# A change to a kernel

A Trainium2 kernel in raw Bass. Each change is traced through the code before it is run; then its result is given, and at the end why.

## The inputs

From the reference program:

~~~python
D_MODEL = 1024
BATCH = 1
SEQ = 512
DEPTH = 2
CHUNK = 64
SB_HEADS = 4
SB_HEAD_DIM = 64
SB_BLOCK = 128
GDN_HEADS = 4
GDN_HEAD_DIM = 128
GDN_CONV = 4
SC_WIDTH = 256
SC_CONV = 3
D_FF = 2816
PLE_DIM = 256
LN_EPS = 1e-5
NORM_EPS = 1e-6
ALPHA = (2 * DEPTH) ** 0.25
BETA = (8 * DEPTH) ** -0.25
SB_WIDTH = SB_HEADS * SB_HEAD_DIM
GDN_WIDTH = GDN_HEADS * GDN_HEAD_DIM
MIX_WIDTH = SB_WIDTH + GDN_WIDTH + SC_WIDTH
OFF_SB = 3 * SB_WIDTH
OFF_GDN_QKV = OFF_SB + 3 * GDN_WIDTH
OFF_GDN_Z = OFF_GDN_QKV + GDN_WIDTH
OFF_GDN_A = OFF_GDN_Z + GDN_HEADS
OFF_GDN_B = OFF_GDN_A + GDN_HEADS
IN_COLS = OFF_GDN_B + 3 * SC_WIDTH
HEAD_DIM = 128
N_MEM_TOK = 256
MEM_HEADS = 4
MEM_W = MEM_HEADS * HEAD_DIM
A_GROUPS = ((128, 1), (512, 4), (2048, 16))
N_A_GROUPS = len(A_GROUPS)
A_HEADS = 8
A_W = A_HEADS * HEAD_DIM
B_Q_HEADS = 8
B_KV_HEADS = 2
B_GROUP = B_Q_HEADS // B_KV_HEADS
B_W = B_Q_HEADS * HEAD_DIM
B_KV_W = B_KV_HEADS * HEAD_DIM
MIX_W = A_W
BRANCH_W = MIX_W + MEM_W
def setup_inputs(seed=0):
    out = dict(first_inputs(seed))
    for name, value in second_inputs(seed + 1).items():
        if name != "x":
            out[name + "_2"] = value
    return out
def setup_inputs(seed=0):
    import zlib
    import numpy as np
    out = dict(_drawn_inputs(seed))
    spreads = {}
    factors = {'gdn_norm_w': 8.0,
     'ple_b_gate': 8.0,
     'norm_g_2': 8.0,
     'mem_norm_g_2': 8.0,
     'mem_qn_g_2': 8.0,
     'mem_kn_g_2': 8.0,
     'qn_a_2': 8.0,
     'kn_a_2': 8.0,
     'qn_b_2': 8.0,
     'kn_b_2': 8.0}
    for name, (base, spread) in spreads.items():
        noise = np.random.default_rng([zlib.crc32(name.encode()), seed]).standard_normal(out[name].shape)
        drawn = base * np.exp(spread * noise) if base else spread * noise
        out[name] = __import__('jax').numpy.asarray(drawn.astype(out[name].dtype))
    for name, factor in factors.items():
        out[name] = (out[name] * factor).astype(out[name].dtype)
    return out
~~~

## The kernel

This version passes the check below. Parts that the changes do not touch are left out, as marked.

~~~python
from collections import namedtuple
from contextlib import ExitStack, contextmanager
import numpy as np
import concourse.bass as bass
from concourse import mybir
P = 128
S = 512
D = 1024
DC = D // P
DEPTH = 2
FF = 2816
FFC = FF // P
# ... lines 13 to 17 left out
NT = S // P
RING = 4
UNIT = 1024
MIX_TILES = 28
N_MEM = 256
# ... lines 23 to 50 left out
M_ONES, M_IDENT, M_UPPER, M_SUFFIX, M_DIAG, M_CAUSAL, M_LEVEL = range(7)
# ... lines 52 to 56 left out
class Link:
# ... lines 58 to 64 left out
    def loop(self, first, count, step):
        with self.eng.Fori(first, first + count) as i:
# ... lines 67 to 70 left out
            done = self.n
        self.n = start + count * step
        self.check = (base, done)
def unit_bases():
    at, u = {}, 0
# ... lines 76 to 85 left out
BASE = unit_bases()
def build(nc, T):
    g = Chip()
    with ExitStack() as ctx:
        at = [(nc.sbuf_base + 31) // 32 * 32]
# ... lines 91 to 97 left out
        g.raw, _ = place("raw", (P, RING, UNIT), F32)
        g.wh, _ = place("w_hi", (P, RING, UNIT), F32R)
        g.wl, _ = place("w_lo", (P, RING, UNIT), F32R)
        g.Y, _ = place("Y", (P, DC, S), F32)
        g.XH, _ = place("x_hi", (P, DC, S), F32R)
        g.XL, _ = place("x_lo", (P, DC, S), F32R)
        g.T, _ = place("T", (P, 7, S), F32)
        g.vec, _ = place("vec", (P, N_VEC), F32)
# ... lines 106 to 111 left out
        end = at[0]
# ... lines 113 to 136 left out
        g.PT_ = over("ple_p", (P, 2, S), F32, 0)
# ... lines 138 to 140 left out
        g.VV = over("v_tok", (P, 3, 4, S), F32, 0)
# ... lines 142 to 144 left out
        g.ROPE = over("rope", (P, 2, S), F32, 78)
        g.RS = over("rstd", (P, 2, S), F32, 82)
        g.MT = over("mem_tmp", (P, 4, N_MEM), F32, 82)
        g.TR = over("rope_partner", (P, S), F32, 86)
        g.OH = over("o_hi", (P, 12, S), F32R, 0)
        g.OL = over("o_lo", (P, 12, S), F32R, 24)
        g.MEM = over("mem", (P, DC, N_MEM), F32, 48)
        g.MH = over("mem_hi", (P, DC, N_MEM), F32R, 56)
        g.ML = over("mem_lo", (P, DC, N_MEM), F32R, 64)
        g.MK = over("mem_k", (P, 4, N_MEM), F32, 48)
        g.MV = over("mem_v", (P, 2, S), F32, 52)
        g.MQ = over("mem_q", (P, 4, S), F32, 56)
        g.G = over("gate", (P, 12, S), F32, 24)
        g.BV = over("b_v", (P, 4, 256), F32, 0)
        g.BK = over("b_k", (P, 2, S), F32, 4)
# ... lines 160 to 166 stand in the diff
            sbvt_done sbv_copied z_mm zs_done ln_done sp_done suf_done arg_done att_done sbo_done
            mixsrc_done mixhi_done mixlo_done qksq_done ss_done ssr_done qkn_done
# ... lines 169 to 175 stand in the diff
        g.raw_landed = [ctx.enter_context(nc.semaphore(f"raw_landed{i}")) for i in range(RING)]
        block = ctx.enter_context(nc.Block())
        block.sync(lambda sp: sync_program(nc, sp, g, T))
        block.gpsimd(lambda pool: pool_program(nc, pool, g, T))
        block.scalar(lambda act: act_program(nc, act, g, T))
        block.vector(lambda dve: dve_program(nc, dve, g, T))
        block.tensor(lambda pe: pe_program(nc, pe, g, T))
# ... lines 183 to 189 stand in the diff
def memory_rest(i, groups):
    u0, r0 = BASE["AB"][i], R_MEM[i]
    ops = [Sum(r0, N_MEM), Sum(r0 + 1, N_MEM)]
    for t in range(2, 4):
        ops += [Unit("mem_k", u0 + 4 + t, t, r0 + t, None), Sum(r0 + t, N_MEM)]
    for t in range(4):
        mid = groups.pop(0) if t >= 2 and groups else None
        ops.append(Unit("mem_q", u0 + 8 + t, t, r0 + 4 + t, mid))
        if t >= 1 and groups:
            ops.append(groups.pop(0))
        ops.append(Sum(r0 + 4 + t, S))
    return ops
def plan_a():
    groups = [Group(0, 16, k) for k in range(18)]
    ops = memory_rest(0, [])
    u = BASE["A"] + U_MEM
# ... lines 206 to 212 stand in the diff
            if groups:
                ops.append(groups.pop(0))
        for hd in range(4):
            for t in range(6):
                r = R_A + 24 * half + 6 * hd + t
                ops.append(Unit("a_qk", u, t, r, None))
                u += 1
                if groups and (hd == 0 or t in (1, 2, 4, 5)):
                    ops.append(groups.pop(0))
                ops.append(Sum(r, S))
            if hd == 0:
                groups = [Group(E_A + 16 * half, 16, k) for k in range(18)]
# ... lines 225 to 230 left out
def plan_b():
    groups = [Group(E_MEM[1], 48, k) for k in range(50)]
# ... lines 233 to 238 left out
    for t in range(8):
        mid = groups.pop(0) if t in (0, 3, 5, 7) else None
        ops += [Unit("b_q", u + 4 + t, t, R_B + 2 + t, mid), groups.pop(0), Sum(R_B + 2 + t, S)]
    for t in range(12):
        mid = groups.pop(0) if groups else None
        ops.append(Unit("gate", u + 12 + t, t, None, mid))
        if groups:
            ops.append(groups.pop(0))
    return ops + groups
def between(ops):
    out, held = [], []
    for op in ops:
# ... lines 251 to 259 stand in the diff
            out.append(op)
    return out + held
GATES_BEFORE, EARLY = 8, 5
PLANS = (between(plan_a()), between(plan_b()))
def att_kind(e):
    if E_A <= e < E_MEM[1]:
        return "a", (e - E_A) // 4, e % 4
    return ("b", (e - E_B) // 4, e % 4) if e >= E_B else ("mem", e % 48 // 4, e % 4)
ATT_WIDTH = {"mem": N_MEM, "a": 768, "b": S}
def classes(x):
# ... lines 270 to 275 stand in the diff
        return g.MK[:, t, :] if t < 4 else g.MQ[:, t - 4, :]
    if r < R_MEM[1]:
        return g.QR[:, (r - R_A) // 6 % 2, (r - R_A) % 6, :]
    return g.BK[:, r - R_B, :] if r < R_B + 2 else g.BQ[:, r - R_B - 2, :]
# ... lines 280 to 282 left out
V_QKN, V_DECAY, V_TURN = 20, 23, 25
OUT_BANK = (5, 6, 7, 4)
# ... lines 285 to 291 left out
SB_OFF = (0, 512, 1024, 896)
# ... lines 293 to 301 left out
HALVES = (slice(0, HALF), slice(HALF, S))
# ... lines 303 to 316 left out
def summed(n, j, half=0):
    return SUM_AT[n] + j + 1 + (half if j in late(n) else 0)
def squared(n, j, half=0):
# ... lines 320 to 338 left out
X_PARTS = (HALVES, (slice(0, S),))
# ... lines 340 to 357 left out
def sync_program(nc, sp, g, T):
    s = g.s
    w = T["weights"]
    def load(k, u, wait):
        src = w[u, :, :]
# ... lines 363 to 371 left out
    with sp.Fori(1, N_UNITS // RING) as i:
        for k in range(RING):
            src = w[bass.ds(sp.snap(i * RING + k), 1), :, :].rearrange("a p n -> p (a n)")
# ... lines 375 to 382 left out
def pool_program(nc, pool, g, T):
# ... lines 384 to 401 left out
    at = 0
    for m in range(DEPTH):
        for n in range(NT):
            low_many(at, BASE[f"mix{m}"] + V_DECAY + 1 + n + RING + 1)
            at = BASE[f"mix{m}"] + V_DECAY + 1 + n + RING + 1
# ... lines 407 to 412 left out
def act_program(nc, act, g, T):
    s, ps, flat = g.s, g.ps, g.flat
    link = Link(act, s.act_link)
    fn = nc.scalar.activation
    eps_ffn, eps_ln, eps_rms, one = (g.small[:, 15, k:k + 1] for k in range(4))
    def vec(name, k, n=1):
        return g.vec[:, VEC[name][0] + k:VEC[name][0] + k + n]
    def log_exp_tables():
        act.preload_act_table_set("natural_log_exp_and_others")
    def hi(u0, i=0):
# ... lines 423 to 439 left out
    def square(n, j, half=None):
        cols = slice(0, S) if half is None else HALVES[half]
# ... lines 442 to 448 left out
    def inv_sqrt(out, src, scale, eps, sem):
        link(fn(out, src, ACT.Ln, scale=scale, bias=eps))
        fn(out, out, ACT.Exp, scale=-0.5).then_inc(sem, 1)
    def mean_square(n, half):
        act.wait_ge(s.stat_done, stat(n, half, 1))
        total, _ = norm_bank(g, n, half)
        fn(g.T[:, 0, HALVES[half]], total, ACT.Square, scale=1.0 / D).then_inc(s.mean_sq, 1)
    def deviation(n, half, eps):
        act.wait_ge(s.var_done, 2 * n + half + 1)
        _, rstd = norm_bank(g, n, half)
        log = g.T[:, 5, HALVES[half]]
        link(fn(log, g.T[:, 6, HALVES[half]], ACT.Ln, bias=eps))
        act.wait_ge(s.centre_done, by_half(n, half, 1))
        fn(rstd, log, ACT.Exp, scale=-0.5).then_inc(s.std_done, 1)
    def x_rstd(i, part):
        total, rstd, _ = rms_bank(g, i, part)
        log = g.T[:, 5, X_PARTS[i][part]]
        act.wait_ge(s.rsum_done, rsum(i, part, DC - 1))
        link(fn(log, total, ACT.Ln, scale=1.0 / D, bias=eps_rms))
        fn(rstd, log, ACT.Exp, scale=-0.5).then_inc(s.std_done, 1)
    def norm(n, eps, units, gates=None, middle=None):
# ... lines 470 to 487 left out
        for half in range(2):
            cols = HALVES[half]
            for j in range(DC):
                z, shift = norm_slot(g, n, j), vec("ln_b", 8 * n + j)
                act.wait_ge(s.norm_done, by_half(n, half, j))
                if n == 7:
                    if j >= 5:
                        act.wait_ge(s.rsum_done, rsum(0, half, j - 5))
                    fn(rms_square(g, 0, half, j), z, ACT.Square, bias=shift).then_inc(s.rsq_done, 1)
                else:
                    fn(g.XH[:, j, cols], z, ACT.Identity, bias=shift).then_inc(s.xhi_done, 1)
                fn(g.Y[:, j, cols], z, ACT.Identity, bias=shift).then_inc(s.x_done, 1)
# ... lines 500 to 527 left out
    def ffn(c, n):
        u0, v0 = BASE[f"in{c}"], BASE[f"out{c}"]
        act.preload_act_table(ACT.Silu)
        with act.Fori(0, FFC // 2) as i:
            for k in range(2):
                act.wait_ge(s.unit_done, i * 4 + (u0 + 2 * k + 1))
# ... lines 534 to 547 left out
        hi(w0 + 4)
        hi(w0 + 5)
        for j in range(4):
            square(n, j)
        for k in range(2, 8):
            hi(w0 + k + 4)
            if k == 4:
                square(n, 4)
        square(n, 5)
# ... lines 557 to 567 stand in the diff
    def mixer(m):
        u0 = BASE[f"mix{m}"]
        for v in range(29):
            if v == 28:
                act.wait_ge(s.unit_done, u0 + 29)
# ... lines 573 to 584 left out
            if v == V_DECAY - 1:
                act.wait_ge(s.gcol_done, m + 1)
                fn(g.small[:, 7, :], g.small[:, 5, :], ACT.Exp).then_inc(s.egc_done, 1)
            if V_DECAY <= v < V_DECAY + NT:
                n = v - V_DECAY
                act.wait_ge(s.gb_mm, 4 * m + n + 1)
                fn(g.EG[:, n, :], ps[:, 0, :], ACT.Exp).then_inc(s.eg_done, 1)
                act.wait_ge(s.dec_in, 4 * m + n + 1)
                link(fn(g.T[:, 4, :], g.T[:, 4, :], ACT.Exp))
                fn(g.T[:, 5, :], g.T[:, 5, :], ACT.Exp).then_inc(s.dec_out, 1)
            if v >= V_TURN:
# ... lines 596 to 600 left out
                for h in range(HEADS):
                    ins = fn(g.KD[:, n, h * P:(h + 1) * P], ps[:, 6, h * P:(h + 1) * P], ACT.Copy,
                             scale=g.small[:, 6, 4 * n + h:4 * n + h + 1])
# ... lines 604 to 614 left out
            if h is not None:
# ... lines 616 to 621 left out
                fn(sp, sp, ACT.Ln, bias=one).then_inc(s.ln_done, 1)
            h = sb_head(v, 2)
            if h is not None:
                act.wait_ge(s.arg_done, 4 * m + h + 1)
                fn(g.ZS[:, h % 2, :], g.ZS[:, h % 2, :], ACT.Exp).then_inc(s.att_done, 1)
            if v == V_GATES:
# ... lines 628 to 632 left out
                fn(g.small[:, 8, 0:4], vec("a_log", 4 * m, 4), ACT.Exp).then_inc(s.gates_out, 1)
# ... lines 634 to 647 left out
        for e in range(m * (STEPS - NT), (m + 1) * (STEPS - NT)):
# ... lines 649 to 653 left out
            for h in range(2):
                at = slice(64 * h, 64 * h + 64)
                fn(g.XS[at, j % 2, :, at], x[at, :, at], ACT.Copy).then_inc(s.xcopy_done, 1)
# ... lines 657 to 666 left out
        for n in range(NT + 2):
# ... lines 668 to 681 left out
            if n >= 2:
                cols = slice((n - 2) * P, (n - 1) * P)
                act.wait_ge(s.mixsrc_done, 6 * m + 2 + n - 1)
                fn(g.XH[:, 2:6, cols], g.CV[:, 0:4, cols], ACT.Copy).then_inc(s.mixhi_done, 1)
        n, v0 = mixer_norm(m), BASE[f"mixout{m}"]
        for j in range(early(n)):
            hi(v0 + j + 4)
            square(n, j)
# ... lines 690 to 696 stand in the diff
        act.preload_act_table(ACT.Sigmoid)
        for j in range(early(n)):
            if j == 4:
                hi(u0 + 9)
            act.wait_ge(s.unit_done, max(gate_unit(u0, j), u0 + PROJ_UNIT[j // 4]) + 1)
# ... lines 702 to 706 left out
            fn(g.T[:, 4 + j % 2, :], ps[:, j % 4, :], ACT.Sigmoid, bias=vec("ple_b", 8 * l + j))\
                .then_inc(s.sig_done, 1)
            hi(u0 + 5 + j + j // 4)
# ... lines 710 to 715 stand in the diff
                memory_split(0)
                act.preload_act_table(ACT.Sigmoid)
        log_exp_tables()
        def gate(j, half):
# ... lines 720 to 723 left out
            else:
                act.wait_ge(s.unit_done, gate_unit(u0, j) + 1)
            link(fn(out, ps[:, LATE_BANK[3][j, half], 0:HALF], ACT.Exp, scale=-1.0,
                    bias=g.small[:, 12, 8 * l + j:8 * l + j + 1]))
            link(fn(out, out, ACT.Ln, bias=one))
            fn(out, out, ACT.Exp, scale=-1.0).then_inc(s.sig_done, 1)
# ... lines 730 to 744 stand in the diff
        if 1 <= k <= n:
            e = e0 + k - 1
            width = ATT_WIDTH[att_kind(e)[0]]
# ... lines 748 to 750 left out
            fn(flat_t[:, 2560:2560 + width], flat[:, 6 * S:6 * S + width], ACT.Copy).then_inc(s.ptc_done, 1)
        if k < n:
            e = e0 + k
            kind, _, _ = att_kind(e)
            width = ATT_WIDTH[kind]
# ... lines 756 to 759 left out
            src = buf if kind == "a" else ps[:, 4 + e % 2, 0:width]
# ... lines 761 to 767 left out
    def memory_split(i):
        act.wait_ge(s.mem_stat, i + 1)
        inv_sqrt(g.MT[:, 3, :], ps[:, (1, 0)[i], 0:N_MEM], 1.0 / D, eps_rms, s.mem_std)
        for j in range(DC):
            act.wait_ge(s.mem_rms, 8 * i + j + 1)
            fn(g.MH[:, j, :], g.MT[:, 1 + j % 2, :], ACT.Copy).then_inc(s.memhi_done, 1)
    def memory(i):
        u0 = BASE["AB"][i]
        def split(part, after):
            _, _, slots = rms_bank(g, i, part)
            for j in range(DC):
                act.wait_ge(s.rms_done, rsq(i, part, j))
                fn(g.XH[:, j, X_PARTS[i][part]], slots[j % 2], ACT.Copy).then_inc(s.xhi_done, 1)
# ... lines 781 to 819 left out
    def attend(i):
        def item(op):
            if isinstance(op, Group):
                group(op)
            else:
                qk_rstd(op.r, op.width)
        for op in PLANS[i]:
            if not isinstance(op, Unit):
                item(op)
# ... lines 829 to 834 stand in the diff
                    if op.t == 0:
                        act.wait_ge(s.qk_done, (R_MEM[1], R_B + 10)[i])
                    fn(g.G[:, op.t, :], ps[:, op.t % 2, :], ACT.Copy).then_inc(s.gate_done, 1)
                    if i == 0 and op.t == GATES_BEFORE:
# ... lines 839 to 845 stand in the diff
        if i == 1:
            act.preload_act_table(ACT.Silu)
        for t in range(0 if i else EARLY, 13):
            finish(i, t)
            if t >= 6 and t % 2 == 0:
                hi(u0 + t // 2 - 3 + 4)
        if i == 0:
            act.wait_ge(s.olo_done, 12)
            act.dma_start(g.MEM[:, :, :], T["mem_t"]).then_inc(s.arena_landed, 16)
            act.dma_start(g.ROPE[:, :, :], T["rope_b"]).then_inc(s.arena_landed, 16)
        for v in range(4, 12):
            if i == 0 and v == 6:
                act.wait_ge(s.arena_landed, 16 * ARENA_LANDED[1])
# ... lines 859 to 866 left out
    act.wait_ge(s.x_landed, 16)
    for j in range(DC):
        fn(g.XH[:, j, :], g.Y[:, j, :], ACT.Copy).then_inc(s.xhi_done, 1)
    for k in range(1, RING):
        hi(k)
    act.wait_ge(s.consts_done, 3)
# ... lines 873 to 881 left out
def dve_program(nc, dve, g, T):
    s, ps, flat = g.s, g.ps, g.flat
    link = Link(dve, s.dve_link)
    v = nc.vector
    ones, ident, upper = g.mat[:, M_ONES, :], g.mat[:, M_IDENT, :], g.mat[:, M_UPPER, :]
    def vec(name, k, n=1):
        return g.vec[:, VEC[name][0] + k:VEC[name][0] + k + n]
# ... lines 889 to 896 left out
    def add_up(acc, sq, j, sem, count):
        if j == 0:
            v.tensor_copy(acc, sq).then_inc(sem, 1)
        else:
            v.tensor_tensor(acc, acc, sq, ALU.add).then_inc(sem, 1)
        dve.wait_ge(sem, count)
    def sum_y(n, j, half=None):
        cols = slice(0, S) if half is None else HALVES[half]
# ... lines 905 to 909 left out
    def sum_sq(n, j, half=None):
        cols = slice(0, S) if half is None else HALVES[half]
# ... lines 912 to 916 left out
    def norm(n, write, middle=None):
# ... lines 918 to 935 left out
        def centre(half, j):
            if j < DC:
                total, _ = norm_bank(g, n, half)
# ... lines 939 to 941 left out
        def scaled(half, j):
            _, rstd = norm_bank(g, n, half)
# ... lines 944 to 959 left out
        for half in range(2):
# ... lines 961 to 973 left out
    def ffn(c, n):
# ... lines 975 to 998 left out
        def write(j, half=None):
            cols = slice(0, S) if half is None else HALVES[half]
            src, ready = (ps[:, j, :], s.y_done) if half is None else \
# ... lines 1002 to 1023 left out
    def mixer(m):
# ... lines 1025 to 1062 left out
        def coupling(j):
            lev = j // NT
            mask, src, out = g.mat[:, M_LEVEL + lev, :], g.M[:, j % NT, :], g.C[:, j % 2, :]
# ... lines 1066 to 1099 left out
        for w in range(29):
# ... lines 1101 to 1104 left out
            src = ps[:, mix_bank(w), :]
# ... lines 1106 to 1224 left out
        def write(j, half=None):
            cols = slice(0, S) if half is None else HALVES[half]
            src, ready = (ps[:, OUT_BANK[j % 4], :], s.y_done) if half is None else \
# ... lines 1228 to 1236 left out
        def write_late(j, half):
            if half == 0:
                dve.wait_ge(s.late_mm, 2 * n + j - 5)
            else:
                dve.wait_ge(s.unit_done, v0 + j + 1)
            write(j, half)
        norm(n, write_late)
    def ple(l):
        n = 4 * l + 3
        for k in range(2):
            dve.wait_ge(s.ph_done, 2 * l + k + 1)
            v.tensor_tensor(g.PL[:, k, :], g.PT_[:, k, :], g.PH[:, k, :], ALU.subtract).then_inc(s.pl_done, 1)
        def write(j, half=None):
# ... lines 1250 to 1252 left out
            v.scalar_tensor_tensor(out=g.Y[:, j, cols], in0=g.Y[:, j, cols], scalar=ALPHA, in1=g.T[:, 6, cols],
                                   op0=ALU.mult, op1=ALU.add).then_inc(s.y_done if half is None else s.ylate_done, 1)
# ... lines 1255 to 1280 left out
    def rms(src, gain, hi, lo, temp, rstd, cols, sem, k0, sem_hi, hi0, sem_lo, lo0):
        def rest(j):
            dve.wait_ge(sem_hi, hi0 + j + 1)
            v.tensor_tensor(lo[:, j, cols], temp[j % 2], hi[:, j, cols], ALU.subtract).then_inc(sem_lo, 1)
# ... lines 1285 to 1296 left out
    def memory_norm(i):
        dve.wait_ge(s.mem_std, i + 1)
        rms(g.MEM, ("mem_g", 8 * i), g.MH, g.ML, [g.MT[:, 1, :], g.MT[:, 2, :]], g.MT[:, 3, :], slice(0, N_MEM),
            s.mem_rms, 8 * i, s.memhi_done, 8 * i, s.memlo_done, 8 * i)
# ... lines 1301 to 1324 stand in the diff
        if kind == "a":
            return g.O[:, hd, c * P:(c + 1) * P]
        return g.O[:, hd + (8 if kind == "mem" else 0), c * P:(c + 1) * P]
    def group(op):
        e0, n, k = op
        e = e0 + k
        if k < n:
            kind, _, c = att_kind(e)
            width = ATT_WIDTH[kind]
# ... lines 1334 to 1340 left out
            else:
                v.tensor_reduce(nb, ps[:, 4 + e % 2, 0:width], AX.X, ALU.max, negate=True).then_inc(s.smax_done, 1)
# ... lines 1343 to 1350 left out
    def memory_raw(i):
        dve.wait_ge(s.unit_done, BASE["AB"][i] + 2)
        for t in range(2):
            v.tensor_copy(g.MK[:, t, :], key_out(g, i, t)).then_inc(s.qraw_done, 1)
    def x_norm(i, part):
        cols = X_PARTS[i][part]
        _, rstd, slots = rms_bank(g, i, part)
        def low(j):
            dve.wait_ge(s.xhi_done, X_SPLIT + rsq(i, part, j))
            v.tensor_tensor(g.XL[:, j, cols], slots[j % 2], g.XH[:, j, cols], ALU.subtract).then_inc(s.xlo_done, 1)
# ... lines 1361 to 1371 left out
    def memory_values(i):
        dve.wait_ge(s.unit_done, BASE["AB"][i] + 6)
        for t in range(2):
            v.tensor_copy(g.MV[:, t, :], ps[:, VALUE_BANK[i][t], :]).then_inc(s.vcopy_done, 1)
    def memory(i):
# ... lines 1377 to 1379 left out
            x_norm(0, 1)
        else:
# ... lines 1382 to 1397 stand in the diff
            if t == 0:
                dve.wait_ge(s.o_done, N_TILES_ATT[i])
            v.tensor_tensor(g.O[:, t, :], g.O[:, t, :], g.G[:, t, :], ALU.mult).then_inc(s.gout_done, 1)
        if t >= 1:
# ... lines 1402 to 1431 stand in the diff
                    if isinstance(mid, Sum):
                        item(mid)
# ... lines 1434 to 1436 left out
    def tail(i):
# ... lines 1438 to 1440 left out
        for half in range(2):
# ... lines 1442 to 1446 left out
            dve.wait_ge(s.unit_done, u0 + 6 * half + 6)
            for j in range(4 * half, 4 * half + 4):
                v.tensor_tensor(g.Y[:, j, :], g.Y[:, j, :], ps[:, j, :], ALU.add).then_inc(s.y_done, 1)
    v.memset(g.small[:, 15, 0:1], 4 * LN_EPS).then_inc(s.gated_done, 1)
    v.memset(g.small[:, 15, 1:2], LN_EPS).then_inc(s.consts_done, 1)
    v.memset(g.small[:, 15, 2:3], EPS).then_inc(s.consts_done, 1)
    v.memset(g.small[:, 15, 3:4], 1.0).then_inc(s.consts_done, 1)
    dve.wait_ge(s.x_landed, 16)
    for j in range(DC):
        dve.wait_ge(s.xhi_done, j + 1)
        v.tensor_tensor(g.XL[:, j, :], g.Y[:, j, :], g.XH[:, j, :], ALU.subtract).then_inc(s.xlo_done, 1)
    dve.wait_ge(s.const_landed, 32)
    for name in ("mem_q", "qn_a", "qn_b"):
        q = g.vec[:, VEC[name][0]:VEC[name][0] + VEC[name][1]]
        v.tensor_scalar(q, q, SCALE, None, ALU.mult).then_inc(s.consts_done, 1)
    v.tensor_scalar(g.small[:, 12, :], g.vec[:, VEC["ple_b"][0]:VEC["ple_b"][0] + 16], -1.0, None, ALU.mult)\
        .then_inc(s.consts_done, 1)
# ... lines 1464 to 1472 left out
def pe_program(nc, pe, g, T):
    s, ps, flat = g.s, g.ps, g.flat
    mm = nc.tensor.matmul
    ones, ident = g.mat[:, M_ONES, :], g.mat[:, M_IDENT, :]
    def weight(u):
        return g.wh[:, u % RING, :], g.wl[:, u % RING, :]
    def tile(u0, i, out, xh, xl, mid=(), joins=None):
        wh, wl = weight(u0)
        pe.wait_ge(s.lo_ready, i * RING + (u0 + 1))
        for kc in range(DC):
# ... lines 1483 to 1493 left out
        ins.then_inc(s.unit_done, 1)
    def split_tiles(q, u0, outs):
        def part(half, tiles, last):
            cols = HALVES[half]
            for kc in range(DC):
                pe.wait_ge(s.xhi_done, x_split(q, half, kc))
                c = slice(kc * P, (kc + 1) * P)
                for t in tiles:
                    wh, wl = weight(u0 + t)
# ... lines 1503 to 1505 left out
                for t in tiles:
                    wh, _ = weight(u0 + t)
# ... lines 1508 to 1517 left out
    def first_tiles(q, u0, outs):
# ... lines 1519 to 1522 left out
        for kc in range(DC):
            pe.wait_ge(s.xhi_done, 8 * q + kc + 1)
            c = slice(kc * P, (kc + 1) * P)
            for t, out in enumerate(outs):
                wh, wl = weight(u0 + t)
# ... lines 1528 to 1530 left out
            for t, out in enumerate(outs):
                wh, _ = weight(u0 + t)
# ... lines 1533 to 1535 left out
    def out_phase(v0, chunks, hi, lo, ready, halves=2):
        per = chunks // 2
        for half in range(halves):
            u0 = v0 + per * half
            def unit(k, i, first, last):
                u = u0 + k
                wh, wl = weight(u)
                pe.wait_ge(s.lo_ready, i * RING + (u + 1))
                ready(k, half, i)
                for kk in range(2):
                    if isinstance(i, int):
                        xh, xl = hi[:, 2 * k + kk, :], lo[:, 2 * k + kk, :]
                    else:
                        at = bass.ds(i * 8 + (2 * k + kk), 1)
# ... lines 1550 to 1568 left out
    def half_tile(out, u, half, ready):
        wh, wl = weight(u)
        cols = HALVES[half]
        if half == 0:
            pe.wait_ge(s.lo_ready, u + 1)
        for kc in range(DC):
# ... lines 1575 to 1579 left out
    def out_tiles(u0, n):
        def block(q, out, cols):
            kc, u = q % FFC, u0 + q // DC
            wh, wl = weight(u)
# ... lines 1584 to 1604 left out
    def stats(n, half):
        cols = HALVES[half]
        total, squares = norm_bank(g, n, half)
# ... lines 1608 to 1631 left out
    def ffn(c, n):
        u0, v0 = BASE[f"in{c}"], BASE[f"out{c}"]
        done = 3 if c else 1
        banks = (0, 2, 1, 3)
# ... lines 1636 to 1662 left out
    def mixer(m):
        u0 = BASE[f"mix{m}"]
        first_tiles(mixer_norm(m), u0, [ps[:, b, :] for b in range(3)])
        for v in range(3, 29):
# ... lines 1667 to 1677 left out
            if v == V_VT:
                pe.wait_ge(s.proj_evac, 29 * m + V_CONV)
                pe.wait_ge(s.gates_in, m + 1)
                for c in range(NT):
                    for t in range(2):
                        at = 6 * S + c * 256 + t * P
# ... lines 1684 to 1695 left out
            if h is not None:
                pe.wait_ge(s.sp_done, 4 * m + h + 1)
                for c in range(NT):
                    for c2 in range(c, NT):
                        at = SB_OFF[c] + (c2 - c) * P
# ... lines 1701 to 1793 left out
        def out_chunk(t, kc, first=False, last=False):
            wh, wl = weight(v0 + t)
# ... lines 1796 to 1844 left out
        for kc in range(2, 6):
            for t in range(3):
                ins = out_chunk(t, kc, last=kc == 5)
                if kc == 5:
                    ins.then_inc(s.unit_done, 1)
# ... lines 1850 to 1859 left out
    def ple(l):
        n, u0 = 4 * l + 3, BASE[f"ple{l}"]
        def projection(half):
            u = u0 + PROJ_UNIT[half]
            wh, wl = weight(u)
            pe.wait_ge(s.lo_ready, u + 1)
# ... lines 1866 to 1871 left out
            ins.then_inc(s.unit_done, 1)
# ... lines 1873 to 1884 left out
        tile(gate_unit(u0, 5), 0, ps[:, 1, :], g.XH, g.XL)
        for j in late(n):
            half_tile(ps[:, LATE_BANK[3][j, 0], 0:HALF], gate_unit(u0, j), 0, s.late_mm)
        pe.wait_ge(s.y_done, y_early(n, 5))
# ... lines 1889 to 1911 stand in the diff
    def scores(e):
        kind, hd, c = att_kind(e)
        if kind == "a":
            qk = g.QR[:, hd % 2, :, :]
            return [(qk[:, 0, natural[c]], qk[:, 1, :], 0, S),
                    (qk[:, 2, natural[c]], qk[:, 3, natural[c]], S, P),
                    (qk[:, 4, natural[c]], qk[:, 5, natural[c]], S + P, P)]
# ... lines 1919 to 1922 left out
        kind, hd, c = att_kind(e)
# ... lines 1924 to 1929 left out
    def group(op):
        e0, n, k = op
        if 1 <= k <= n:
# ... lines 1933 to 1938 left out
            at = 1024 + 768 * (e % 2)
# ... lines 1940 to 1943 left out
        if k >= 2:
            e = e0 + k - 2
            kind, hd, _ = att_kind(e)
            pe.wait_ge(s.vcopy_done, V_A + 12 * (hd // 4 + 1) if kind == "a" else
# ... lines 1948 to 1959 left out
        if k < n:
            e = e0 + k
            kind, hd, _ = att_kind(e)
            pe.wait_ge(s.qk_done, R_A + 6 * (hd + 1) if kind == "a" else
# ... lines 1964 to 1972 left out
    def memory(i):
# ... lines 1974 to 1978 left out
        pe.wait_ge(s.memlo_done, 8 * i + 8)
        if i == 0:
# ... lines 1981 to 1992 left out
            pe.wait_ge(s.qraw_done, 2)
# ... lines 1994 to 2003 left out
    def item(op):
        if isinstance(op, Group):
            group(op)
        else:
# ... lines 2008 to 2014 stand in the diff
            if isinstance(op, Unit) and op.kind == "mem_q" and op.t == 0:
                pe.wait_ge(s.xlo_done, X_SPLIT + 8 * (i + 2))
            if isinstance(op, Unit) and op.kind in ("mem_k", "mem_q") and op.t == (3, 0)[i]:
                pe.wait_ge(s.vcopy_done, V_MEM[i] + 2)
            if not isinstance(op, Unit):
# ... lines 2020 to 2035 stand in the diff
                    pe.wait_ge(s.gate_done, 12 * i + op.t - 1)
# ... lines 2037 to 2045 stand in the diff
                    tile(op.u, 0, ps[:, op.r % 2, :], g.XH, g.XL, op.mid)
    def tail(i):
# ... lines 2048 to 2070 left out
def weight_moving(w, width):
    n, kk = w.shape[1] // width, UNIT // width
    return w.reshape(DC // kk, kk, P, n, width).transpose(3, 0, 2, 1, 4).reshape(n * DC // kk, P, UNIT)
def weight_stream(x):
    parts = []
    for l in range(DEPTH):
        for half in range(2):
# ... lines 2078 to 2083 left out
            if half == 0:
# ... lines 2085 to 2089 left out
                order = np.concatenate([w[:, 0:2304], sc, w[:, 2304:2816]], axis=1)
# ... lines 2091 to 2103 left out
    for half in range(2):
        for grp in range(3):
            at = 6 * a_w + grp * a_w + half * 512
            parts.append(weight_moving(w[:, at:at + 512], S))
        for hd in range(4 * half, 4 * half + 4):
            for grp in range(3):
                for part in range(2):
                    at = part * 3 * a_w + grp * a_w + hd * P
# ... lines 2112 to 2117 left out
    return np.concatenate(parts, axis=0)
# ... lines 2119 to 2128 left out
    return np.concatenate([sep[n] for n in VEC], axis=1)
# ... lines 2130 to 2143 left out
def window_masks():
    i = np.arange(P)[:, None]
    out = np.zeros((P, NT, 768), np.float32)
    for c in range(NT):
        out[:, c, 0:S] = np.where(abs(c + 4 * i - CLASS_ORDER[None]) <= 64, 0, MASKED)
    j = np.arange(P)[None]
    out[:, :, S:S + P] = np.where(abs(i - j) <= 64, 0, MASKED)[:, None]
    out[:, :, S + P:] = np.where((i - j) % 4 == 0, 0, MASKED)[:, None]
    return out.astype(mybir.dt.np(BF16))
def rotations():
    def angles(pos, dim, theta):
        inv = np.float32(theta) ** (-np.arange(0, dim, 2, dtype=np.float32) / np.float32(dim))
# ... lines 2156 to 2165 stand in the diff
    import concourse.bacc as _bacc
    from concourse.bass_utils import run_bass_kernel_spmd as _run
    x = {k: np.asarray(v) for k, v in inputs.items()}
    rope_a, rope_b = rotations()
    arrays = {
        "weights": weight_stream(x),
        "x_t": feature_major(x["x"][0]),
        "p_t": np.stack([feature_major(x["p"][0, 0]), feature_major(x["p"][1, 0][CLASS_ORDER])], axis=1),
# ... lines 2174 to 2183 left out
    T = {k: nc.dram_tensor("in_" + k, a.shape, mybir.dt.from_np(a.dtype), kind="ExternalInput").ap()
         for k, a in arrays.items()}
# ... lines 2186 to 2191 left out
~~~

## The check

Each version is built for the chip and then run in the instruction-level simulator with its race detector on. The run must end, and the outputs must be finite and agree with the reference within bounds. A version can fail by a data race, a semaphore race, a deadlock, NaN or inf, wrong values, a read of memory that it has not written, or a refusal by the build. The simulator fills memory that was never written with NaN and refuses most reads of bytes that still belong to an earlier tile.

## Change 1, to the kernel above

~~~diff
--- before.py
+++ after.py
@@ -160,7 +160,7 @@
         g.BQ = over("b_q", (P, 8, S), F32, 8)
         g.ps = ctx.enter_context(nc.psum_tensor("ps", [P, 8, S], F32))
         g.flat = g.ps[:, :, :].rearrange("p b n -> p (b n)")
-        names = """x_landed const_landed arena_landed hi_ready lo_ready unit_done consts_done
+        names = """x_landed const_landed arena_landed ple_landed hi_ready lo_ready unit_done consts_done
             silu_done gated_done hhi_done hlo_done y_done ylate_done late_mm ysum_done sq_done sqsum_done stat_done
             var_done std_done centre_done norm_done x_done xhi_done xlo_done mean_sq rsq_done rsum_done xsum_done mem_sq mem_sum mem_stat mem_std mem_rms dve_link act_link out_landed
             ph_done pl_done sig_done proj_evac cvs_done z_done
@@ -169,7 +169,7 @@
             ab_t gates_in gates_out g_done gcol_mm gcol_done ug_done gb_mm eg_done kd_in so_done egc_done
             xzero_done ea_done dec_in dec_out kk_mm m_done kt_done kd_done vt_done vb_done c_done xmat_done xcopy_done ymat_done turn_done dcopy_done
             e_done qdec_done ks_done r_done vn_mm vn_done o_mm o_copied ds_mm s_done osq_done oss_mm osr_done
-            memhi_done memlo_done qraw_done qsq_done qss_mm qrs_done qk_done vcopy_done
+            value_mm rope_read memhi_done memlo_done qraw_done qsq_done qss_mm qrs_done qk_done vcopy_done
             s_mm smax_done p_done pn_done pt_mm ptc_done o_mm2 o_done gate_done silu_g_done gout_done ohi_done olo_done proj_copied
             sort_in sort_out rms_done""".split()
         g.s = namedtuple("Semaphores", names)(*(ctx.enter_context(nc.semaphore(n)) for n in names))
@@ -183,7 +183,7 @@
 Unit = namedtuple("Unit", "kind u t r mid")
 Sum = namedtuple("Sum", "r width")
 Group = namedtuple("Group", "e0 n k")
-R_MEM, E_MEM, ARENA_LANDED = (0, 56), (0, 48), (5, 7)
+R_MEM, E_MEM, ARENA_LANDED = (0, 56), (0, 48), (3, 5)
 R_A, E_A, R_B, E_B = 8, 16, 64, 64
 V_MEM, V_A, V_B = (0, 26), 2, 28
 N_TILES_ATT = (48, 96)
@@ -206,7 +206,7 @@
     for half in range(2):
         for t in range(12):
             mid = None
-            if half and t in (0, 1, 3) and groups:
+            if half and t in (1, 2, 3) and groups:
                 mid = groups.pop(0)
             ops.append(Unit("a_v", u, 12 * half + t, None, mid))
             u += 1
@@ -251,9 +251,6 @@
         if isinstance(op, Sum):
             held.append(op)
         elif isinstance(op, Unit):
-            if op.kind in ("a_v", "b_v"):
-                out += held
-                held = []
             out.append(op._replace(mid=tuple(held) + ((op.mid,) if op.mid else ())))
             held = []
         else:
@@ -270,6 +267,10 @@
     return x.rearrange("p (i c) -> p c i", c=NT)
 def rows_of(x):
     return x.rearrange("p (c i) -> p c i", c=NT)
+def roped(r):
+    return R_A <= r < R_MEM[1] or r >= R_B
+def rms_of(g, r, width):
+    return g.RS[:, r % 2, 0:width] if width == N_MEM else g.ps[:, 2, :]
 def normed(g, r):
     if r in range(R_MEM[0], R_MEM[0] + 8) or r in range(R_MEM[1], R_MEM[1] + 8):
         t = r % 8
@@ -557,11 +558,11 @@
         square(n, 6)
         def arena():
             act.wait_ge(s.unit_done, v0 + FFC)
-            act.dma_start(g.PT_[:, :, :], T["p_t"][:, c // 2, :, :]).then_inc(s.arena_landed, 16)
+            act.dma_start(g.PT_[:, :, :], T["p_t"][:, c // 2, :, :]).then_inc(s.ple_landed, 16)
             if c == 3:
                 act.dma_start(g.MEM[:, :, :], T["mem_t"]).then_inc(s.arena_landed, 16)
                 act.dma_start(g.MASK[:, :, :], T["masks"]).then_inc(s.arena_landed, 16)
-                act.dma_start(g.ROPE[0:32, :, :], T["rope_a"]).then_inc(s.arena_landed, 16)
+                act.dma_start(g.ROPE[:, :, :], T["rope_a"]).then_inc(s.arena_landed, 16)
         norm(n, eps_ffn, [w0 + 12, w0 + 13, w0 + 14], None, arena if c % 2 else None)
     def mix_hi(m, k, chunk, src):
         fn(g.XH[:, chunk, :], src, ACT.Copy).then_inc(s.mixhi_done, 1)
@@ -690,7 +691,7 @@
         norm(n, eps_ln, [v0 + 10, v0 + 11])
     def ple(l):
         n, u0 = 4 * l + 3, BASE[f"ple{l}"]
-        act.wait_ge(s.arena_landed, (16, 80)[l])
+        act.wait_ge(s.ple_landed, 16 * (l + 1))
         for k in range(2):
             fn(g.PH[:, k, :], g.PT_[:, k, :], ACT.Copy).then_inc(s.ph_done, 1)
         hi(u0 + 4)
@@ -710,6 +711,7 @@
             if j >= 1:
                 square(n, j - 1)
             if l == 1 and j == 2:
+                act.wait_ge(s.arena_landed, 16 * ARENA_LANDED[0])
                 memory_squares(0)
             if l == 1 and j == 3:
                 log_exp_tables()
@@ -730,15 +732,21 @@
         act.wait_ge(s.consts_done, 7)
         norm(n, eps_ln, [u0 + 12, u0 + 13] + ([u0 + 14, u0 + 15] if l else []), gate)
     def qk_square(r, src, width=S):
-        act.wait_ge(s.qraw_done, r + 1)
+        if roped(r):
+            act.wait_ge(s.rope_read, r + 1 - (R_A if r < R_MEM[1] else R_A + 8))
+            src = ps[:, r % 2, :]
+        else:
+            act.wait_ge(s.qraw_done, r + 1)
         if r >= 2:
             act.wait_ge(s.qss_mm, r - 1)
         fn(g.T[:, r % 2, 0:width], src, ACT.Square).then_inc(s.qsq_done, 1)
     def qk_rstd(r, width=S):
+        log = g.RS[:, r % 2, 0:width]
         act.wait_ge(s.qss_mm, r + 1)
-        if r >= 2:
+        if width == N_MEM and r >= 2:
             act.wait_ge(s.qk_done, r - 1)
-        inv_sqrt(g.RS[:, r % 2, 0:width], ps[:, 2, 0:width], 1.0 / P, eps_rms, s.qrs_done)
+        link(fn(log, ps[:, 2, 0:width], ACT.Ln, scale=1.0 / P, bias=eps_rms))
+        fn(rms_of(g, r, width), log, ACT.Exp, scale=-0.5).then_inc(s.qrs_done, 1)
     flat_t = g.T[:, :, :].rearrange("p a b -> p (a b)")
     def group(op):
         e0, n, k = op
@@ -829,6 +837,8 @@
             else:
                 for mid in op.mid:
                     item(mid)
+                if op.r is not None and roped(op.r):
+                    qk_square(op.r, None)
                 hi(op.u + 4)
                 if op.kind == "gate":
                     act.wait_ge(s.unit_done, op.u + 1)
@@ -839,7 +849,7 @@
                         act.preload_act_table(ACT.Silu)
                         for t in range(EARLY):
                             finish(i, t)
-                elif op.r is not None:
+                elif op.r is not None and not roped(op.r):
                     qk_square(op.r, normed(g, op.r), N_MEM if op.kind == "mem_k" else S)
     def tail(i):
         u0 = BASE["AB"][i] + (U_A, U_B)[i] - 12
@@ -1301,24 +1311,44 @@
     def qk_raw(r, u, out, bank, width=S):
         dve.wait_ge(s.unit_done, u + 1)
         v.tensor_copy(out, ps[:, bank, 0:width]).then_inc(s.qraw_done, 1)
-    def qk_apply(r, x, gain, width=S, rope=None):
+    def qk_gain(r):
+        if r % 56 < 8:
+            return vec("mem_k" if r % 56 < 4 else "mem_q", r // 56)
+        if r < R_MEM[1]:
+            t = (r - R_A) % 6
+            return vec("kn_a" if t % 2 else "qn_a", t // 2)
+        return vec("kn_b" if r < R_B + 2 else "qn_b", 0)
+    def qk_rope(r, u):
+        x, gain, raw = normed(g, r), qk_gain(r), ps[:, r % 2, :]
+        cos, sin = g.ROPE[:, 0, :], g.ROPE[:, 1, :]
+        dve.wait_ge(s.consts_done, 7)
+        dve.wait_ge(s.unit_done, u + 1)
+        v.scalar_tensor_tensor(out=x, in0=raw, scalar=gain, in1=cos, op0=ALU.mult, op1=ALU.mult)
+        if r < R_MEM[1]:
+            n, partner = 32, ps[0:32, 3, :]
+            ins = v.scalar_tensor_tensor(out=g.TR[0:32, :], in0=raw[0:32, :], scalar=gain[0:32], in1=sin[0:32, :],
+                                         op0=ALU.mult, op1=ALU.mult)
+        else:
+            n, partner = P, ps[:, 3, :]
+            v.scalar_tensor_tensor(out=partner[0:64, :], in0=raw[64:128, :], scalar=gain[64:128], in1=sin[64:128, :],
+                                   op0=ALU.mult, op1=ALU.mult)
+            ins = v.scalar_tensor_tensor(out=partner[64:128, :], in0=raw[0:64, :], scalar=gain[0:64],
+                                         in1=sin[0:64, :], op0=ALU.mult, op1=ALU.mult)
+        ins.then_inc(s.rope_read, 1)
+        dve.wait_ge(s.rope_read, r + 1 - (R_A if r < R_MEM[1] else R_A + 8))
+        if r < R_MEM[1]:
+            link(v.stream_shuffle(partner, g.TR[0:32, :], [(i + 16) % 32 for i in range(32)]))
+        v.tensor_tensor(x[0:n, :], x[0:n, :], partner, ALU.add).then_inc(s.qraw_done, 1)
+    def qk_apply(r, width):
+        x, rstd = normed(g, r), rms_of(g, r, width)
         dve.wait_ge(s.qrs_done, r + 1)
         dve.wait_ge(s.consts_done, 7)
-        ins = v.scalar_tensor_tensor(out=x, in0=x, scalar=gain, in1=g.RS[:, r % 2, 0:width], op0=ALU.mult,
-                                     op1=ALU.mult)
-        if rope is not None:
-            link(ins)
-            n = rope
-            swap = g.TR[0:n, :]
-            if n == 32:
-                link(v.stream_shuffle(swap, x[0:32, :], [(i + 16) % 32 for i in range(32)]))
-            else:
-                v.tensor_copy(g.TR[0:64, :], x[64:128, :])
-                link(v.tensor_copy(g.TR[64:128, :], x[0:64, :]))
-            link(v.tensor_tensor(swap, swap, g.ROPE[0:n, 1, :], ALU.mult))
-            link(v.tensor_tensor(x[0:n, :], x[0:n, :], g.ROPE[0:n, 0, :], ALU.mult))
-            ins = v.tensor_tensor(x[0:n, :], x[0:n, :], swap, ALU.add)
-        ins.then_inc(s.qk_done, 1)
+        dve.wait_ge(s.qraw_done, r + 1)
+        if roped(r):
+            v.tensor_tensor(x, x, rstd, ALU.mult).then_inc(s.qk_done, 1)
+        else:
+            v.scalar_tensor_tensor(out=x, in0=x, scalar=qk_gain(r), in1=rstd, op0=ALU.mult, op1=ALU.mult)\
+                .then_inc(s.qk_done, 1)
     flat_t = g.T[:, :, :].rearrange("p a b -> p (a b)")
     def out_of(e):
         kind, hd, c = att_kind(e)
@@ -1382,16 +1412,6 @@
             memory_raw(1)
             x_norm(1, 0)
             memory_values(1)
-    def norm_tile(r, width):
-        x = normed(g, r)
-        if r % 56 < 8:
-            i = r // 56
-            qk_apply(r, x, vec("mem_k" if width == N_MEM else "mem_q", i), width)
-        elif r < R_MEM[1]:
-            t = (r - R_A) % 6
-            qk_apply(r, x, vec("kn_a" if t % 2 else "qn_a", t // 2), rope=32)
-        else:
-            qk_apply(r, x, vec("kn_b" if r < R_B + 2 else "qn_b", 0), rope=P)
     def finish(i, t):
         if t < 12:
             dve.wait_ge(s.silu_g_done, 12 * i + t + 1)
@@ -1402,30 +1422,41 @@
             dve.wait_ge(s.ohi_done, 12 * i + t)
             v.tensor_tensor(g.OL[:, t - 1, :], g.O[:, t - 1, :], g.OH[:, t - 1, :], ALU.subtract)\
                 .then_inc(s.olo_done, 1)
+    def value_copy(op, c):
+        done = 3 * (op.t // 4 if op.kind == "a_v" else 6)
+        if c < NT - 1:
+            dve.wait_ge(s.value_mm, done + c + 1)
+        else:
+            dve.wait_ge(s.unit_done, op.u + 1)
+        out, src = (g.VV[:, op.t % 12 // 4, c, :], ps[:, c, :]) if op.kind == "a_v" else \
+            (g.BV[:, c, :], ps[:, c, 0:256])
+        v.tensor_copy(out, src).then_inc(s.vcopy_done, 1)
     def attend(i):
         dve.wait_ge(s.arena_landed, 16 * ARENA_LANDED[i])
         def item(op):
             if isinstance(op, Group):
                 group(op)
             else:
-                norm_tile(op.r, op.width)
+                qk_apply(op.r, op.width)
         for op in PLANS[i]:
             if not isinstance(op, Unit):
                 item(op)
             else:
+                ends = (op.kind, op.t) == ("b_v", 1) or op.kind == "a_v" and op.t % 4 == 3
+                if ends:
+                    first = 0 if (op.kind, op.t) == ("a_v", 15) else 2
+                    for c in range(first):
+                        value_copy(op, c)
                 for mid in op.mid:
                     if isinstance(mid, Group):
                         item(mid)
-                if op.kind == "a_v" and op.t % 4 == 3:
-                    dve.wait_ge(s.unit_done, op.u + 1)
-                    if op.t == 15:
+                if ends:
+                    if not first:
                         dve.wait_ge(s.o_mm2, E_A + 16)
-                    for c in range(NT):
-                        v.tensor_copy(g.VV[:, op.t % 12 // 4, c, :], ps[:, c, :]).then_inc(s.vcopy_done, 1)
-                elif op.kind == "b_v" and op.t == 1:
-                    dve.wait_ge(s.unit_done, op.u + 1)
-                    for c in range(NT):
-                        v.tensor_copy(g.BV[:, c, :], ps[:, c, 0:256]).then_inc(s.vcopy_done, 1)
+                    for c in range(first, NT):
+                        value_copy(op, c)
+                elif op.r is not None and roped(op.r):
+                    qk_rope(op.r, op.u)
                 elif op.r is not None:
                     qk_raw(op.r, op.u, normed(g, op.r), op.r % 2, N_MEM if op.kind == "mem_k" else S)
                 for mid in op.mid:
@@ -1889,23 +1920,31 @@
         half_tile(ps[:, LATE_BANK[3][6, 1], 0:HALF], gate_unit(u0, 6), 1, s.unit_done)
         stats(n, 0)
         half_tile(ps[:, LATE_BANK[3][7, 1], 0:HALF], gate_unit(u0, 7), 1, s.unit_done)
-    def value_unit(u, v, kks, width, hi, lo, cols, banks, mid=(), freed=None):
+    def value_unit(u, v, kks, width, hi, lo, cols, banks, mid=(), freed=None, after=None):
         wh, wl = weight(u)
         pe.wait_ge(s.lo_ready, u + 1)
-        for kk in range(kks):
-            if kk == kks // 2:
+        order = range(len(cols)) if after is None else (0, 3, 1, 2)
+        end = (v + 1) * kks == DC and len(cols) == NT
+        for i, t in enumerate(order):
+            if i == len(cols) // 2:
                 for op in mid:
                     item(op)
-            kc = v * kks + kk
-            w = slice(kk * width, (kk + 1) * width)
-            first, last = kc == 0, kc == DC - 1
-            for t, c in enumerate(cols):
-                if first and freed is not None:
-                    pe.wait_ge(s.vcopy_done, freed + t + 1)
-                out = ps[:, banks[t], 0:width]
-                mm(out, hi[:, kc, c], wh[:, w], start=first, stop=False)
-                mm(out, hi[:, kc, c], wl[:, w], start=False, stop=False)
-                ins = mm(out, lo[:, kc, c], wh[:, w], start=False, stop=last)
+            if after is not None and banks[t] != 2:
+                pe.wait_ge(s.qraw_done, after + (1 if banks[t] else 0))
+            if after is not None and banks[t] == 2:
+                pe.wait_ge(s.qk_done, after + 1)
+            if v == 0 and freed is not None:
+                pe.wait_ge(s.vcopy_done, freed + t + 1)
+            out = ps[:, banks[t], 0:width]
+            for kk in range(kks):
+                kc = v * kks + kk
+                w = slice(kk * width, (kk + 1) * width)
+                first, last = kc == 0, kc == DC - 1
+                mm(out, hi[:, kc, cols[t]], wh[:, w], start=first, stop=False)
+                mm(out, hi[:, kc, cols[t]], wl[:, w], start=False, stop=False)
+                ins = mm(out, lo[:, kc, cols[t]], wh[:, w], start=False, stop=last)
+            if end and i < NT - 1:
+                ins.then_inc(s.value_mm, 1)
         ins.then_inc(s.unit_done, 1)
     flat_t = g.T[:, :, :].rearrange("p a b -> p (a b)")
     natural = [slice(c * P, (c + 1) * P) for c in range(NT)]
@@ -2008,7 +2047,7 @@
             r, width = op
             pe.wait_ge(s.qsq_done, r + 1)
             if r:
-                pe.wait_ge(s.qrs_done, r)
+                pe.wait_ge(s.qrs_done if width == N_MEM else s.qk_done, r)
             mm(ps[:, 2, 0:width], ones, g.T[:, r % 2, 0:width], start=True, stop=True).then_inc(s.qss_mm, 1)
     def attend(i):
         for op in PLANS[i]:
@@ -2020,16 +2059,12 @@
                 item(op)
             elif op.kind == "a_v":
                 grp, half = op.t % 12 // 4, op.t // 12
-                if op.t % 12 == 0:
-                    pe.wait_ge(s.qraw_done, R_A + 24 * half)
-                    pe.wait_ge(s.qrs_done, R_A + 24 * half)
                 value_unit(op.u, op.t % 4, 2, S, g.XH, g.XL, natural, range(4), op.mid,
-                           V_A + 12 * half + 4 * (grp - 1) if grp else None)
+                           V_A + 12 * half + 4 * (grp - 1) if grp else None,
+                           R_A + 24 * half - 1 if op.t % 12 == 0 else None)
             elif op.kind == "b_v":
-                if op.t == 0:
-                    pe.wait_ge(s.qraw_done, R_B + 2)
-                    pe.wait_ge(s.qrs_done, R_B + 2)
-                value_unit(op.u, op.t, 4, 256, g.XH, g.XL, natural, range(4), op.mid)
+                value_unit(op.u, op.t, 4, 256, g.XH, g.XL, natural, range(4), op.mid, None,
+                           R_B + 1 if op.t == 0 else None)
             elif op.kind == "gate":
                 pe.wait_ge(s.qraw_done, (R_MEM[1], R_B + 10)[i])
                 if op.t >= 2:
@@ -2037,9 +2072,11 @@
                 tile(op.u, 0, ps[:, op.t % 2, :], g.XH, g.XL, op.mid)
             else:
                 pe.wait_ge(s.qraw_done, op.r - 1)
-                if op.kind in ("a_qk", "b_q"):
-                    pe.wait_ge(s.vcopy_done, V_B + 4 if op.kind == "b_q" else
-                               V_A + 12 * (1 + (op.r - R_A) // 24))
+                if op.kind == "b_q":
+                    pe.wait_ge(s.vcopy_done, V_B + (4 if op.t else 1))
+                if op.kind == "a_qk":
+                    half, t = divmod(op.r - R_A, 24)
+                    pe.wait_ge(s.vcopy_done, V_A + 12 * half + (12 if t else 9))
                 if op.kind == "mem_k":
                     tile(op.u, 0, ps[:, op.r % 2, 0:N_MEM], g.MH, g.ML, op.mid)
                 else:
@@ -2156,10 +2193,13 @@
         return pos.astype(np.float32)[:, None] * inv.astype(np.float32)[None]
     def table(ang):
         c, s = np.cos(ang).T, np.sin(ang).T
-        return np.stack([np.concatenate([c, c]), np.concatenate([-s, s])], axis=1).astype(np.float32)
+        return np.stack([np.concatenate([c, c]), np.concatenate([s, -s])], axis=1).astype(np.float32)
     pos = CLASS_ORDER
     b = np.concatenate([angles(pos // 64, 64, 10000.0), angles(pos % 64, 64, 10000.0)], axis=1)
-    return table(angles(pos, 32, 500000.0)), table(b)
+    a = np.zeros((P, 2, S), np.float32)
+    a[:, 0] = 1.0
+    a[:32] = table(angles(pos, 32, 500000.0))
+    return a, table(b)
 def feature_major(a):
     return np.ascontiguousarray(a.T.reshape(-1, P, a.shape[0]).transpose(1, 0, 2))
 def kernel(**inputs):
~~~

### Trace

1. Hunks in order.
 - Semaphores: `ple_landed`, `value_mm`, `rope_read` are added. `ARENA_LANDED` becomes (3, 5).
 - `plan_a`: group mids move from t (0, 1, 3) to (1, 2, 3). `between` no longer flushes held Sums before `a_v`/`b_v`.
 - `roped`, `rms_of`: for width S the rstd now lives in PSUM bank 2.
 - ACT: DMA semaphores are split, `rope_a` is loaded on 128 partitions, `qk_square` reads bank r%2, and `qk_rstd` writes its log to RS and its rstd to `rms_of`.
 - DVE: `qk_rope` (bank 3 as partner, TR), `qk_apply`, and `value_copy` with early copies.
 - PE: `value_unit` puts columns outermost, with per-bank waits; Sum waits, `a_qk`/`b_q` waits change.
 - Host: the sine signs flip and `rope_a` is padded with 1 and 0.

2. DMA counts. `arena` runs for c = 1 and 3, so `ple_landed` reaches 16 and then 32, which `16 * (l + 1)` meets. `arena_landed` receives MEM, MASK and ROPE at c = 3, so 48 is the full total. `tail(0)` adds two DMAs, giving 80 = 16·5. Every wait is for a full total, so no partial fill can meet it. MEM's early reader `memory_squares(0)` now has its own wait for 48 just before it.

3. ROPE on 128 partitions. The tile is declared (P, 2, S), at 78 to 82 KiB, with RS at 82. The same columns were already loaded on 32 partitions at this moment. The source is `np.zeros((P, 2, S))`, so shapes agree and rows 32 to 127 hold cos 1, sin 0, written before the full-height read of `cos`.

4. Rotation values. Old: out[j] = x[j]·c + x[j+16]·(−s) for j < 16. New: TR[k] = raw[k]·gain[k]·sin[k], then shuffled, so out[j] takes sin[j+16], which the new table makes −s; for j ≥ 16 it takes +s. For B, `partner[0:64]` uses `sin[64:128]` = −s. The rstd is one number per token, so applying it after rotation gives the same result, and the squares are still taken of the raw projection.

5. Operand legality in `qk_rope`. Each instruction has at most one PSUM tensor input (`raw` or `partner`); the Trainium skill's PSUM page says a second would read as zeros. In `in0=raw[64:128, :], scalar=gain[64:128], in1=sin[64:128, :]` all inputs start at partition 64. Outputs to PSUM are fp32. `stream_shuffle` reads SBUF TR and writes `ps[0:32, 3, :]`; VectorE may write 4-byte dtypes to PSUM. The Trainium skill names no PSUM exception for the shuffle, so a little doubt remains there.

6. Ordering inside `qk_rope`. The last product increments `rope_read`, and DVE waits for it: r = 8 gives 1, r = 55 gives 48, r = 64 gives 64+1−16 = 49, r = 73 gives 58. That wait covers the earlier products on the strict FIFO. The shuffle goes through `link`. The final add increments `qraw_done`, and `qk_apply` waits for r + 1 before reading x. The same-engine read-after-write warning is therefore met at each step.

7. Bank r%2: can PE overwrite raw while ACT squares it? Tile r+2 waits only `qraw_done` r+1, a DVE count. But Sum(r) is in the mid of unit r+1, and there PE waits `qsq_done, r + 1`. So the square of r ends before tile r+2 begins. DVE and ACT do not read the bank together, because the square waits `rope_read`, set after DVE's last raw read.

8. Bank 2. ACT runs Ln from the bank, then Exp into it, linked. DVE reads after `qrs_done`. The next S-wide Sum(r) waits `qk_done` r, so the apply of r−1 is over. A 256-wide Sum waits only `qrs_done`: Sum(1) to Sum(3) follow 256-wide tiles whose rstd is in RS. Sum(56) follows r = 55, whose rstd is in bank 2; gate 0 of the first attention has ACT wait `qk_done` 56 before its gate copy, and PE's later gates wait `gate_done`. Closed.

9. RS. Sum(4) is S-wide, so `qk_rstd(4)` drops its `qk_done` wait and overwrites RS[0], read by apply 2. It waits `qss_mm` 5, which PE issues after `qk_done` 4. Closed transitively. Later S-wide logs are read only by ACT.

10. First value unit, half 1: after = 31, order (0, 3, 1, 2). Bank 0 waits `qraw_done` 31 (r = 30); Sum(30) already ran in unit 31. Bank 3 waits 32, when the partner add is over. Then the mid issues Sum(31) into bank 2, waiting `qsq_done` 32, so bank 1 is free of the square. Bank 1 waits 32, and bank 2 waits `qk_done` 32. Does that last wait hang? ACT's mid runs `qk_rstd(31)`, and DVE, for this non-ending unit, runs `qk_apply(31)` without waiting for the unit. No cycle. Half 0 has after = 7, with the same pattern; b has 65.

11. `value_mm`. Only a unit with (v+1)·kks = 8 and four columns increments: a_v at t%4 = 3 and b_v at t = 1, three each. These units have `after` None, so order is 0 to 3 and count matches column. `done` is 3·(t//4), 0 to 15 for a_v, 18 for b_v. The memory units in view have two-bank values (`VALUE_BANK[i][t]`, t < 2); their PE call is left out. PE runs the mid after banks 0 and 1 have incremented, so DVE's early copies precede its group without a cycle.

12. VV reuse. op.t = 15 takes first = 0 and waits `o_mm2` 32. Groups: 18 minus 12 popped in heads 1 to 3 leaves 6; t = 0 appends 1, t = 1 two, t = 2 two, t = 3 takes the sixth in its mid. PE therefore issues the last group before the wait. Next units wait `freed + t + 1`, as copies proceed in column order.

13. After the values: `a_qk` t = 0 (bank 0) waits V_A+9, the copy of bank 0 in the third group; t = 1 waits 12, before Sum enters bank 2. In half 1 the counts gain 12. `b_q` waits 29, then 32. DVE's first partner write to bank 3 follows its own copy of that bank.

14. Cycle check over a middle unit. DVE: groups, `qk_rope(r+1)`, `qk_apply(r)`. PE's mid Sum(r) needs apply(r−1), from the previous unit. ACT: `qk_rstd(r)`, square(r+1), then `hi(u+4)`; PE's unit u needs weights split four units earlier. No loop closes. QR's reuse at head 2 waits `unit_done` of its tile, after head 0's scores on PE.

15. Gates and tail: gates use banks 0 and 1 after `qraw_done` 56 or 74, and Sum(55) or Sum(73) sits in gate 0's mid before bank 1 is reused. The tail's use of banks 2 and 3 follows `gate_done`, behind ACT's `qk_done` wait.

16. Weighing. No fault was found in the printed lines. The riskiest new access is the rstd held in bank 2 against the next PE write, closed by `pe.wait_ge(s.qrs_done if width == N_MEM else s.qk_done, r)` and `pe.wait_ge(s.qk_done, after + 1)`. Residual doubt lies in the shuffle into PSUM and the left-out memory lines. The forecast is a pass.

Verdict before the run: it passes the check (chance of passing: 85 in 100).

### Result

The version passed the check.

## Why change 1 passed

A near version failed with a data race:

~~~text
PsumBankConflict: PSUM bank conflict (core 0): Activation READ(ps) and the earlier PE WRITE(ps) both use PSUM bank 2, partitions 0-31, and nothing orders them: the earlier instruction is PE instruction #10530 and engine Activation is only synchronized with PE instructions through #10529.
Prior Instruction I-18194 :  PE Matmult wait:S[qk_done]>=0 out=[dt.float32@ps_set+1280:[[4096, 128], [1, 256]]] in=[dt.float32@T_55_set+512:[[3584, 128], [1, 256]], dt.float32@mat_57_set:[[1664, 128], [1, 128]]] start_tensor_calc=True stop_tensor_calc=True tile_size=(128, 128) tile_position=(0, 0)  update:S[qss_mm]++1
[cut]
~~~

From that version to this one (the hunks that bear on the fault; 4 others are left out):

~~~diff
--- before.py
+++ after.py
@@ -270,9 +270,6 @@
 def roped(r):
     return R_A <= r < R_MEM[1] or r >= R_B
-def square_sum(g, r, width):
-    at = r % 2 * N_MEM if width == N_MEM else 0
-    return g.ps[:, 2, at:at + width]
-def sum_free(r, width):
-    return r - r % 2 if width == N_MEM else r
+def rms_of(g, r, width):
+    return g.RS[:, r % 2, 0:width] if width == N_MEM else g.ps[:, 2, :]
 def normed(g, r):
     if r in range(R_MEM[0], R_MEM[0] + 8) or r in range(R_MEM[1], R_MEM[1] + 8):
@@ -745,8 +742,10 @@
         fn(g.T[:, r % 2, 0:width], src, ACT.Square).then_inc(s.qsq_done, 1)
     def qk_rstd(r, width=S):
-        total, log = square_sum(g, r, width), g.RS[:, r % 2, 0:width]
+        log = g.RS[:, r % 2, 0:width]
         act.wait_ge(s.qss_mm, r + 1)
-        link(fn(log, total, ACT.Ln, scale=1.0 / P, bias=eps_rms))
-        fn(total, log, ACT.Exp, scale=-0.5).then_inc(s.qrs_done, 1)
+        if width == N_MEM and r >= 2:
+            act.wait_ge(s.qk_done, r - 1)
+        link(fn(log, ps[:, 2, 0:width], ACT.Ln, scale=1.0 / P, bias=eps_rms))
+        fn(rms_of(g, r, width), log, ACT.Exp, scale=-0.5).then_inc(s.qrs_done, 1)
     flat_t = g.T[:, :, :].rearrange("p a b -> p (a b)")
     def group(op):
@@ -2047,6 +2048,6 @@
             pe.wait_ge(s.qsq_done, r + 1)
             if r:
-                pe.wait_ge(s.qk_done, sum_free(r, width))
-            mm(square_sum(g, r, width), ones, g.T[:, r % 2, 0:width], start=True, stop=True).then_inc(s.qss_mm, 1)
+                pe.wait_ge(s.qrs_done if width == N_MEM else s.qk_done, r)
+            mm(ps[:, 2, 0:width], ones, g.T[:, r % 2, 0:width], start=True, stop=True).then_inc(s.qss_mm, 1)
     def attend(i):
         for op in PLANS[i]:
~~~

The easiest place to break is PSUM bank 2, which takes each Sum from PE, is read by ACT, and now also holds the wide rstd that DVE reads. `pe.wait_ge(s.qrs_done if width == N_MEM else s.qk_done, r)` orders each Sum after the previous Sum's readers in bank 2, except Sum(56), which follows a wide tile and rests on the gate waits of step 8. A 256-wide Sum after another one needs only ACT to be finished, because `rms_of` puts the earlier rstd in `g.RS`. A wide Sum after another wide one needs DVE's apply, because the earlier rstd stays in bank 2.

The near version split bank 2 into two column halves (`at = r % 2 * N_MEM`) and waited for `sum_free`, which is `r - r % 2` for a 256-wide Sum. For r = 1 that is `wait:S[qk_done]>=0`, no wait at all. The message shows that matmul: out at `ps_set+1280`, which is 1024 + 256, the second half of bank 2, with input `T_55_set+512`, slot 1. ACT's read, likely the Ln of Sum(0) in the first half, was unordered against it.

Disjoint columns do not help. The PSUM page of the Trainium skill states that two engines on one bank and quadrant at once collide even at different addresses, and the message applies the same rule. Here Sum(1) waits for `qrs_done` 1, so ACT has left the bank.

The trace in hindsight. The forecast was right. Step 8 decided it: it separates the 256-wide Sums, which wait only `qrs_done`, from the wide ones, which wait `qk_done`; step 16 names the same line as the riskiest access, and the near version's message falls on that wait, though with ACT's read as the other access and not the held rstd. The recounts hold: `rope_read` 49 and 58, three `value_mm` increments for each ending unit, six groups left before the values of half 1 with the last taken in the mid of t = 3, and waits of 29 then 32. Step 15 on gate 0's mid in the first plan and on the tail, and step 14's claim that no loop closes, rest partly on left-out lines. The pass settles the doubt about `stream_shuffle` into PSUM for the simulator only; on the chip it is not run.

To carry over. When a change shares or splits a PSUM bank between tiles, check that each PE write waits for the last other-engine access to the whole bank. Separate columns do not replace that wait, and a computed wait value should be evaluated at its smallest index, where it may be 0.
